# A change to a kernel

A Trainium2 kernel in raw Bass. Each change is traced through the code before it is run; then its result is given, and at the end why.

## The inputs

From the reference program:

~~~python
D_MODEL = 1024
BATCH = 1
SEQ = 512
DEPTH = 2
MEM_LEN = 256
EPS = 1e-6
SSM_HEADS = 16
SSM_HEAD_DIM = 64
D_SSM = SSM_HEADS * SSM_HEAD_DIM
SSM_GROUPS = 4
SSM_STATE = 128
SSM_CONV = 4
SSM_CHUNK = 128
CONV_CH = D_SSM + 2 * SSM_GROUPS * SSM_STATE
MLA_HEADS = 16
QK_NOPE = 64
QK_ROPE = 32
V_DIM = 64
Q_LORA = 384
KV_LORA = 256
D_ATTN = MLA_HEADS * V_DIM
ROPE_THETA = 10000.0
Q_BLOCK = 128
D_MIX = D_SSM + D_ATTN
_O1 = D_SSM
_O2 = _O1 + CONV_CH
_O3 = _O2 + SSM_HEADS
_O4 = _O3 + Q_LORA
_O5 = _O4 + KV_LORA
D_IN = _O5 + QK_ROPE
IN_SPLITS = (_O1, _O2, _O3, _O4, _O5)
MEM_HEADS = 4
MEM_HEAD_DIM = D_MODEL // MEM_HEADS
D_FF = 2816
FFN_CONV = 3
CTX_LEN = 256
GRID_W = 64
N_MIXERS = 3
HEAD_DIM = 64
N_HEADS = D_MODEL // HEAD_DIM
N_KV_HEADS = max(1, N_HEADS // 4)
NA_WIN_H = 8
NA_WIN_W = 16
NA_QCOLS = 16
NA_KCOLS = NA_QCOLS + NA_WIN_W
SWA_RADIUS = 128
D_FF_2 = ((8 * D_MODEL // 3 + 127) // 128) * 128
CONV_W = 3
RMS_EPS = 1e-6
NEG_INF = -1e30
def setup_inputs(seed=0):
    out = dict(first_inputs(seed))
    for name, value in second_inputs(seed + 1).items():
        if name != "x":
            out[name + "_2"] = value
    return out
def setup_inputs(seed=0):
    import zlib
    import numpy as np
    out = dict(_drawn_inputs(seed))
    spreads = {}
    factors = {'ssm_norm': 3.758,
     'q_norm': 4.401,
     'attn_out_norm': 3.351,
     'norm_mem_q': 8.0,
     'norm_mem_kv': 8.0,
     'norm_ffn': 3.464,
     'ffn_conv_b': 3.363,
     'g_attn_2': 8.0,
     'g_ffn_2': 6.501,
     'na_g_q_2': 8.0,
     'na_g_k_2': 8.0,
     'na_rpb_2': 6.698,
     'swa_g_q_2': 8.0,
     'swa_g_k_2': 8.0,
     'swa_sink_2': 8.0,
     'ffn_conv_b_2': 6.983}
    for name, (base, spread) in spreads.items():
        noise = np.random.default_rng([zlib.crc32(name.encode()), seed]).standard_normal(out[name].shape)
        drawn = base * np.exp(spread * noise) if base else spread * noise
        out[name] = jnp.asarray(drawn.astype(out[name].dtype))
    for name, factor in factors.items():
        out[name] = (out[name] * factor).astype(out[name].dtype)
    return out
~~~

## The kernel

This version passes the check below. Parts that the changes do not touch are left out, as marked.

~~~python
from contextlib import ExitStack
import numpy as np
import concourse.bass as bass
from concourse import mybir
F32 = mybir.dt.float32
F32R = mybir.dt.float32r
I32 = mybir.dt.int32
ALU = mybir.AluOpType
ACT = mybir.ActivationFunctionType
AX = mybir.AxisListType
P = 128
SEQ, CTX, DM = 512, 256, 1024
LAYERS = 2
KD = DM // P
QB = SEQ // P
EPS = 1e-6
SSM_HEADS, SSM_DIM, GROUPS, STATE = 16, 64, 4, 128
PER_GROUP = SSM_HEADS // GROUPS
XBC = (SSM_HEADS * SSM_DIM + 2 * GROUPS * STATE) // P
TAPS = 4
NOPE, ROPE, VD = 64, 32, 64
QL, KVL = 384 // P, 256 // P
MLA_HEADS, PAIRS = 16, 8
MEM = 256
MEM_HEADS = 4
FF = 2816 // P
FTAPS = 3
HEADS, HD, KV_HEADS = 16, 64, 4
# ... lines 29 to 69 left out
    at, tile, split, chunk = {}, 0, 0, 0
# ... lines 71 to 79 left out
    at, n = {}, 0
    def add(name, k):
        nonlocal n
        at[name] = n
# ... lines 84 to 100 left out
def build(nc, a_stream, a_x, a_mem, a_ctx, a_pos, a_cols, a_const, a_bias, a_mod, a_out):
    L, n_tiles = place_linears()
    COL, n_cols = columns()
    with ExitStack() as stack:
# ... lines 105 to 154 left out
        ps = stack.enter_context(nc.psum_tensor("ps", [P, 8, 512], F32))
        psf = ps[:, :, :].rearrange("p b n -> p (b n)")
        def cut(at, *shape, of=arena):
            n = int(np.prod(shape))
            assert at + n <= ARENA
            v = of[:, at:at + n]
            return v if len(shape) == 1 else v.rearrange(
                "p (" + " ".join("abc"[:len(shape)]) + ") -> p " + " ".join("abc"[:len(shape)]),
                **{k: s for k, s in zip("abc", shape)})
        def cut_parts(at, *shape):
            return cut(at, *shape, of=arena_parts)
        def K(name):
            return const[:, CONST_AT[name]:CONST_AT[name] + P]
        def col(key, i=0):
            return cols[:, bass.ds(COL[key] + i, 1)] if not isinstance(i, int) else cols[:, COL[key] + i:COL[key] + i + 1]
        ident, ones = K("ident"), K("ones")
        xbc = cut(0, XBC, SEQ)
        z = cut(8192, KD, SEQ)
        w_high, w_rest = cut_parts(18432, 2, TILE), cut_parts(20480, 2, TILE)
        small = cut(12288, SMALL, SEQ)
        qT = cut(15872, 4, SEQ)
        kT = cut(17920, 4, SEQ)
# ... lines 177 to 185 stand in the diff
            return spare[k // 4][0:16, k % 4, :]
        cbm = spare[0]
        btok = hc[:, 0:6, :].rearrange("p a b -> p (a b)").rearrange("p (g c n) -> p g c n", g=GROUPS, c=3)
        ecs, mdec = sq, conv
        cs_h = [prob[:, 0, 0:512], prob[:, 1, 0:512], probT[:, 0, 0:512], probT[:, 1, 0:512]]
        mod_tile = [spare[0][:, 0:2, :], spare[0][:, 2:4, :], sq[:, 0:2, :], sq[:, 2:4, :]]
        mod_acc = [ps[:, 5 + v, :] for v in range(2)]
        mod_whole = [spare[1][:, v, :] for v in range(2)]
        m_in = cut(14336, KD, MEM)
        m_h, m_rest = cut_parts(16384, KD, MEM), cut_parts(12288, KD, MEM)
        m_q = cut(4096, KD, SEQ)
        m_k = cut(8192, KD, MEM)
        m_v = cut(10240, 2, DM)
        glu = cut(0, FF, SEQ)
# ... lines 200 to 212 left out
        q2 = cut(0, KD, SEQ)
        k2 = cut(4096, KD, SEQ + CTX)
        v2 = cut(10240, 6, DM)
        v2_swa = cut(7168, 6, KV_HEADS * HD)
        qc2 = cut(16384, KD, CTX)
        v2_shifted = nc.alloc_sbuf_tensor_at("v2_shifted", [P, 3, DM], F32, offset=place["rstd"])
        na_prob = [quarters[:, 2 * s:2 * s + 2, :].rearrange("p a b -> p (a b)") for s in range(2)]
        na_probT = [cut(20480 + 1024 * s, 1024) for s in range(2)]
        swa_prob = [cut(8704 + 1024 * s, 1024) for s in range(2)]
        swa_probT = [cut(11264 + 1024 * s, 1024) for s in range(3)]
        bias_of = [t[:, :, :].rearrange("p a b -> p (a b)").rearrange("p (a b k) -> p a b k", a=2, b=QB) for t in (sq, conv)]
        S = {}
        for name in ("mem_in", "pos_in", "cols_in", "const_in", "tables_in", "ctx_in", "stored", "tile_used", "lin_free",
                     "sq_ready", "sq_added", "norm_mm", "mixed", "squared_gain", "final_done", "turned_sum", "spread", "var_ready", "std_ready", "newton", "rstd_ready", "normed", "modded",
                     "conv_base", "conv_tap", "xbc_ready", "silu_ready", "glu_ready",
                     "h_half", "h_ready", "raw_half", "raw_used", "tile_half", "half_ready", "rest_ready", "gh_ready", "g_ready", "ang", "trig", "rope_done", "kpe_mul", "kpe_ready", "q_proj", "q_evac", "k_evac", "v_evac", "o_evac",
# ... lines 229 to 238 stand in the diff
        mod_landed = [sem(f"mod_landed{i}") for i in range(MOD_TILES)]
        x_in = [sem(f"x_in{k}") for k in range(KD)]
        def wait(eng, name, value):
            if not isinstance(value, int) or value > 0:
                eng.wait_ge(S[name] if isinstance(name, str) else name, value)
        def repeat(eng, count, body, tail=False, head=1):
            for i in range(head if count > 2 else 1):
                body(i)
            if count == 2:
# ... lines 248 to 291 left out
        def pre_high_act(act, pre, ready, chunks):
            for k in chunks:
                for name, value in ready(k):
                    wait(act, name, value)
                act.activation(pre.high[k], x[:, k, :], ACT.Identity, scale=pre.gain_of(k)).then_inc(S["pre_high"], 1)
        def pre_rest_dve(dve, pre, chunks):
            for k in chunks:
                dve.wait_ge(S["pre_high"], pre.at + k + 1)
                dve.scalar_tensor_tensor(out=pre.rest[k], in0=x[:, k, :], scalar=pre.gain_of(k), in1=pre.high[k].bitcast(F32),
                                         op0=ALU.mult, op1=ALU.subtract).then_inc(S["pre_rest"], 1)
        def pre_scale_dve(dve, pre, lin, nm, to, name):
            dve.tensor_copy(rstd[:, :], nm.rows()).then_inc(S["pre_rows"], 1)
            dve.wait_ge(S["pre_rows"], pre.at // KD + 1)
# ... lines 305 to 307 left out
        def squares_act(act, nm, src, ready, chunks=None, before={}):
            for k in chunks or range(nm.n):
                if k in before:
                    before[k]()
                if k == 0:
                    wait(act, "norm_mm", nm.mm0)
                for name, value in ready(k):
                    wait(act, name, value)
                if k >= 4 and nm.adds:
                    act.wait_ge(S["sq_added"], nm.add0 + max(1, k - 4))
                elif k >= 4:
                    act.wait_ge(S["norm_mm"], nm.mm0 + k - 3)
                act.activation(sq[:, k % 4, :nm.w], src(k), ACT.Square).then_inc(S["sq_ready"], 1)
        def squares_pool(pool, nm, chunks=None):
# ... lines 322 to 329 left out
        def norm_pe(pe, nm, only=None):
            wait(pe, "std_ready", nm.i)
            wait(pe, "var_ready", nm.exact0)
            parts = [(std[:, :nm.w], "sq_added", nm.add0 + nm.adds)] if nm.adds else []
            parts += [(sq[:, k % 4, :nm.w], "sq_ready", nm.sq0 + k + 1) for k in range(nm.adds + bool(nm.adds), nm.n)]
            for n, (part, name, value) in enumerate(parts):
                if only and n not in only:
                    continue
                pe.wait_ge(S[name], value)
                if nm.turned is None:
                    mm = pe.matmul(ps[:, nm.bank, :nm.w], ones, part, start=n == 0, stop=n == len(parts) - 1)
                else:
                    c = nm.columns
                    weights = ones[:, 0:1] if c == 1 else pair_of_ones[:, n, :]
                    for t in range(nm.w // P):
                        at = (n * 4 + t) * c
                        mm = pe.matmul(ps[:, nm.bank, at:at + c], part[:, t * P:(t + 1) * P], weights, start=True, stop=True)
                mm.then_inc(S["norm_mm"], 1)
            assert len(parts) == nm.sums
# ... lines 349 to 360 left out
        def root_act(act, nm):
# ... lines 362 to 367 left out
            act.activation(root, total, ACT.Sqrt, bias=col("eps"), scale=1.0 / nm.features).then_inc(S["std_ready"], 1)
# ... lines 369 to 399 left out
        def scale_dve(dve, nm, src, gain_of, dst, chunks=None, ready=lambda k: ()):
            for k in chunks or range(nm.n):
                for name, value in ready(k):
                    wait(dve, name, value)
                dve.scalar_tensor_tensor(out=dst(k), in0=src(k), scalar=gain_of(k), in1=nm.rows(), op0=ALU.mult,
                                         op1=ALU.mult).then_inc(S["normed" if nm.counted else "final_done"], 1)
# ... lines 406 to 410 left out
        def split_dve(dve, nm, src, gain_of, high, rest, shift=None, moved=None, chunks=None, before=None, inverse=True):
# ... lines 412 to 414 left out
            def scale(k):
# ... lines 416 to 418 left out
            def leave(k):
                dve.wait_ge(S["half_ready"], nm.half0 + k + 1)
                to, top = rest(k), high(k).bitcast(F32)
                if moved:
                    ins = dve.tensor_tensor(to, moved(k), top, ALU.subtract)
                elif shift:
                    ins = dve.scalar_tensor_tensor(out=to, in0=slot(nm, k), scalar=shift(k), in1=top, op0=ALU.add,
                                                   op1=ALU.subtract)
                else:
                    ins = dve.tensor_tensor(to, slot(nm, k), top, ALU.subtract)
                ins.then_inc(S["rest_ready"], 1)
# ... lines 430 to 437 left out
        def high_act(act, nm, high, shift=None, moved=None, chunks=None):
            for k in chunks or range(nm.n):
                act.wait_ge(S["normed"], nm.normed0 + k + 1)
                to, of_ = high(k), slot(nm, k)
                if moved:
                    wait(act, "rest_ready", nm.half0 + k - 3)
                    act.activation(by_columns(moved(k), False), by_columns(of_, True), ACT.Identity, bias=shift(k))
                    act.activation(by_columns(to, False), by_columns(of_, True), ACT.Identity, bias=shift(k)).then_inc(S["half_ready"], 1)
                elif shift:
                    act.activation(to, of_, ACT.Identity, bias=shift(k)).then_inc(S["half_ready"], 1)
# ... lines 448 to 624 left out
        def linear_each(eng, lin, op, half=None, tail=False, head=1, ahead=0):
# ... lines 626 to 698 left out
        def heads_of(a):
            return slice(a * HD, (a + 1) * HD)
        def att_pe(pe, A, p, half, par, first, last, fill={}):
# ... lines 702 to 751 left out
        def att_dve(dve, A, p, half, par, first, last, then={}):
# ... lines 753 to 781 left out
        def att_act(act, A, p, half, par, first, last, then={}):
# ... lines 783 to 837 left out
        lat_high, lat_rest = lat_spaces[:QL + KVL], lat_spaces[QL + KVL:]
        mw_space = hc_parts[:, 0:6, :].rearrange("p a b -> p (a b)")
        SECTIONS = [(0, QL * P), (QL * P, 2 * QL * P), (2 * QL * P, (2 * QL + KVL) * P)]
        mw_high = [mw_space[:, 0:QL * P], mw_space[:, 2 * QL * P:3 * QL * P], rstd_parts[:, 0:KVL * P]]
        mw_rest = [mw_space[:, QL * P:2 * QL * P], mw_space[:, 3 * QL * P:4 * QL * P], rstd_parts[:, KVL * P:2 * KVL * P]]
# ... lines 843 to 868 left out
        def mla_project(pe, l, p, par):
# ... lines 870 to 890 left out
            def keys():
                pe.wait_ge(S["q_evac"], 2 * i + 1)
                if p >= FIRST_SPLIT:
# ... lines 894 to 897 left out
                    mm.then_inc(S["k_proj"], 1)
# ... lines 899 to 913 left out
        def mla_pe(pe, l):
            units = mla_units(l)
            first = U_MLA[l]
            pe.wait_ge(S["normed"], N[l]["kv"].done)
# ... lines 918 to 1013 left out
        def mla_act(act, l):
            units = mla_units(l)
            lin = L["mla", l]
            def evac_k(p):
                par = p % 2
                if p >= FIRST_SPLIT:
                    act.wait_ge(S["k_proj"], l * (PAIRS - FIRST_SPLIT) + p - FIRST_SPLIT + 1)
# ... lines 1021 to 1031 left out
            def exps(un):
# ... lines 1033 to 1035 left out
                act.activation(un.prob, un.scores, ACT.Exp, bias=nmax[:, un.c], accum_out=psum_of[:, un.c]).then_inc(S["p_done"], 1)
# ... lines 1037 to 1058 left out
        def mla_squares_pool(pool, nm, l):
# ... lines 1060 to 1069 left out
            for k in range(QL + KVL):
                pool.wait_ge(S["lat_high"], l * (QL + KVL) + k + 1)
                pool.tensor_tensor(lat_rest[k], small[:, k, :], lat_high[k].bitcast(F32), ALU.subtract).then_inc(S["lat_rest"], 1)
# ... lines 1073 to 1079 left out
        def rope_dve(dve):
# ... lines 1081 to 1085 left out
            def chain(ins):
                step[0] += 1
                ins.then_inc(S["ang"], 1)
# ... lines 1089 to 1118 left out
        def dt_act(act, l):
            a0, d0 = 9 * l, 15 * l
            def exponent():
# ... lines 1122 to 1126 left out
                act.activation(row_of(2), row_of(1), ACT.Exp, scale=-1.0).then_inc(S["dt_a"], 1)
                act.activation(decay_a[:, :], cols[r16, COL["a_log", l]:COL["a_log", l] + 1], ACT.Exp).then_inc(S["dt_a"], 1)
# ... lines 1129 to 1131 left out
            def ends():
                act.wait_ge(S["dt_d"], d0 + 14)
                for c in range(QB):
                    end = c * P + P - 1
                    act.activation(row_of(1)[:, c * P:(c + 1) * P], row_of(7)[:, c * P:(c + 1) * P], ACT.Exp, scale=-1.0,
                                   bias=row_of(7)[:, end:end + 1]).then_inc(S["dt_a"], 1)
            return exponent, log, ends
        def dt_dve(dve, l):
# ... lines 1140 to 1156 left out
            for c in range(QB):
                cc = slice(c * P, (c + 1) * P)
                after(10, lambda: dve.tensor_tensor_scan(row_of(7)[:, cc], ones[r16, :], row_of(2)[:, cc], 0.0, ALU.mult, ALU.add))
            dve.wait_ge(S["tcol"], l + 1)
            dve.tensor_copy(tcols[:, :, :], ps[:, 4, 0:192].rearrange("p (k n) -> p k n", k=3)).then_inc(S["dt_d"], 1)
        def dt_pe(pe, l):
            pe.wait_ge(S["dt_a"], 9 * (l + 1))
            for kind, row in enumerate((0, 7, 1)):
                for c in range(QB):
                    at = (kind * QB + c) * 16
                    mm = pe.transpose(ps[:, 4, at:at + 16], row_of(row)[:, c * P:(c + 1) * P], ident[r16, 0:16])
            mm.then_inc(S["tcol"], 1)
        def tcol(kind, c, h0, hn):
            return tcols[:, kind, :].rearrange("p (c h) -> p c h", h=16)[:, c, h0:h0 + hn]
        CC = slice(0, QB)
        def ssd_pe(pe, l):
            pe.wait_ge(S["xbc_ready"], XBC * (l + 1))
            for j in range(KD):
                if j >= 2:
                    pe.wait_ge(S["xd_evac"], l * KD + j - 1)
                for c in range(QB):
                    mm = pe.transpose(ps[:, j % 2, c * P:(c + 1) * P], xbc[:, j, c * P:(c + 1) * P], ident)
                mm.then_inc(S["xs_t"], 1)
            pe.wait_ge(S["o_evac"], MLA_HEADS * (l + 1))
            for g in range(GROUPS):
                if g >= 2:
                    pe.wait_ge(S["b_evac"], l * GROUPS + g - 1)
                for c in range(QB - 1):
                    mm = pe.transpose(ps[:, 2 + g % 2, c * P:(c + 1) * P], xbc[:, KD + g, c * P:(c + 1) * P], ident)
                mm.then_inc(S["b_t"], 1)
            for g in range(GROUPS):
                if g >= 2:
                    pe.wait_ge(S["cb_evac"], l * GROUPS + g - 1)
                for c in range(QB):
# ... lines 1191 to 1201 stand in the diff
                        pe.wait_ge(S["t_ready"], at)
# ... lines 1203 to 1235 stand in the diff
                act.activation(btok[:, g, :, :], ps[:, 2 + g % 2, 0:384].rearrange("p (c n) -> p c n", c=3), ACT.Copy)\
                   .then_inc(S["b_evac"], 1)
            root_act(act, N[l]["attn"])
            for g in range(GROUPS):
                at = l * SSM_HEADS + g * PER_GROUP
                if g > 0:
                    act.wait_ge(S["prev_step"], 5 * (l * GROUPS + g))
                for r in range(PER_GROUP):
# ... lines 1244 to 1258 stand in the diff
            attention_highs(act, l, GROUPS - 1)
        def attention_highs(act, l, g):
            for k in (2 * g, 2 * g + 1):
# ... lines 1262 to 1267 stand in the diff
            dve.wait_ge(S["dt_d"], 15 * (l + 1))
            for j in range(KD):
                dve.wait_ge(S["xs_t"], l * KD + j + 1)
                dve.tensor_tensor(xd[:, :, j * P:(j + 1) * P].rearrange("p c (h d) -> p c h d", h=2),
                                  ps[:, j % 2, :].rearrange("p (c h d) -> p c h d", c=QB, h=2),
                                  tcol(0, CC, 2 * j, 2).unsqueeze(3).to_broadcast([P, QB, 2, 64]), ALU.mult).then_inc(S["xd_evac"], 1)
            for g in range(GROUPS):
                dve.wait_ge(S["cb_done"], l * GROUPS + g + 1)
                dve.tensor_tensor(cbm[:, g, :].rearrange("p (c n) -> p c n", c=QB), ps[:, 4 + g % 2, :].rearrange("p (c n) -> p c n", c=QB),
                                  K("lower").unsqueeze(1).to_broadcast([P, QB, P]), ALU.mult).then_inc(S["cb_evac"], 1)
            for g in range(GROUPS):
# ... lines 1279 to 1316 stand in the diff
                for c in range(QB - 1):
                    ins = pool.tensor_tensor(xd2[:, c, :].rearrange("p (h d) -> p h d", h=4),
# ... lines 1319 to 1329 stand in the diff
                    act.wait_ge(S["xbc_ready"], l * XBC + i * 4 + (j - 3))
                act.activation(conv[:, j, :], ps[:, j, :], ACT.Identity, bias=col(("conv_b", l), m),
                               scale=col(("conv_w", l), m + (TAPS - 1) * XBC)).then_inc(S["conv_base"], 1)
                act.wait_ge(S["lin_free"], L["xbc", l].chunk0 + m + 1)
                act.activation(xbc[:, m, :], conv[:, j, :], ACT.Silu).then_inc(S["xbc_ready"], 1)
            linear_each(act, L["xbc", l], op, high)
        CB_FIRST = [l * (XBC + 2 * FF) for l in range(LAYERS)]
        CB_UP = [CB_FIRST[l] + XBC for l in range(LAYERS)]
# ... lines 1338 to 1340 left out
        at = 0
        for l in range(LAYERS):
            TAPS_AT["xbc", l] = at
# ... lines 1344 to 1349 left out
        def taps_dve(dve, lin, base0, taps0, width, taps, then=None, half=None, head=1):
            inner = len(taps) - 1
            def op(i, j, m):
                dve.wait_ge(S["conv_base"], base0 + m + 1)
                for n, (w, shift) in enumerate(taps):
                    if n:
                        dve.wait_ge(S["conv_tap"], taps0 + m * inner + n)
                    if shift > 0:
                        to, of = conv[:, j, shift:width], ps[:, j, 0:width - shift]
                    else:
                        to, of = conv[:, j, 0:width + shift], ps[:, j, -shift:width]
                    dve.scalar_tensor_tensor(out=to, in0=of, scalar=w(m), in1=to, op0=ALU.mult, op1=ALU.add)\
# ... lines 1362 to 1366 left out
        def up_act(act, lin, key_w, key_b, base_tap, pair0, width, down, then=None, head=1, pre=None):
            def op(i, j, m):
                if pre and isinstance(i, int) and i == 0 and j < 2:
                    act.wait_ge(S["pre_scaled"], pre.scaled + j + 1)
                if not (isinstance(i, int) and i == 0):
                    act.wait_ge(S["glu_ready"], pair0 + i * 2 + (j // 2 - 1))
                act.activation(conv[:, j, :width], ps[:, j, :width], ACT.Identity, bias=col(key_b, m),
                               scale=col(key_w, m + base_tap * 2 * FF)).then_inc(S["conv_base"], 1)
# ... lines 1375 to 1403 left out
        D_AT, at = {}, 0
# ... lines 1405 to 1457 left out
        def down_dve(dve, key, to, width, gate=None, then={}, split=False):
            lin = L[key]
            def add(half):
                for m in range(4 * half, 4 * half + 4):
                    if gate is None:
                        ins = dve.tensor_tensor(to[:, m, :], to[:, m, :], ps[:, m, :width], ALU.add)
                    else:
                        ins = dve.scalar_tensor_tensor(out=to[:, m, :], in0=ps[:, m, :width], scalar=gate(m), in1=to[:, m, :],
                                                       op0=ALU.mult, op1=ALU.add)
                    ins.then_inc(S["lin_free"], 1)
# ... lines 1468 to 1490 left out
        def residual_dve(dve, lin, to, width, gate=None, then=None, half=None):
            def op(i, j, m):
                if gate is None:
                    ins = dve.tensor_tensor(to[:, m, :], to[:, m, :], ps[:, j, :width], ALU.add)
                else:
                    ins = dve.scalar_tensor_tensor(out=to[:, m, :], in0=ps[:, j, :width], scalar=gate(m), in1=to[:, m, :],
                                                   op0=ALU.mult, op1=ALU.add)
                ins.then_inc(S["lin_free"], 1)
# ... lines 1499 to 1505 left out
        def mod_load(act, l, g, j):
            at = group_at(l, g)
            wait(act, "mod_step", at * STEPS + 4 * (j + 1) - STEPS)
            src = a_mod[l, g, j] if isinstance(g, int) else a_mod[l, bass.ds(g, 1), j].rearrange("g p n -> (g p) n")
            act.dma_start(mod_tile[j].rearrange("p a b -> p (a b)"), src).then_inc(mod_landed[j], 16)
        def mod_tile_dve(dve, l, g, j):
            at = group_at(l, g)
            dve.wait_ge(mod_landed[j], at * 16 + 16)
            for kk in range(2):
                for v in range(2):
                    n, k = 4 * j + 2 * kk + v, 2 * j + kk
                    part, last = mod_tile[j][:, kk, :], n >= STEPS - 2
                    wait(dve, "mod_step", at * STEPS + (n - 1))
                    if last:
                        wait(dve, "mod_summed", at)
                    if n < 2:
                        dve.tensor_scalar(mod_acc[v], part, cond[:, k, v:v + 1], None, ALU.mult).then_inc(S["mod_step"], 1)
                    else:
                        dve.scalar_tensor_tensor(out=mod_whole[v] if last else mod_acc[v], in0=part, scalar=cond[:, k, v:v + 1],
                                                 in1=mod_acc[v], op0=ALU.mult, op1=ALU.add).then_inc(S["mod_step"], 1)
        def mod_sum_pe(pe, l, g):
            at = group_at(l, g)
            pe.wait_ge(S["mod_step"], at * STEPS + STEPS)
# ... lines 1529 to 1532 left out
            mm.then_inc(S["mod_summed"], 1)
        def mod_add_dve(dve, l, g):
            at = group_at(l, g)
            dve.wait_ge(S["mod_summed"], at + 1)
            if isinstance(g, int):
                to, bias = mod[:, l, 4 * g:4 * g + 4, :], cols[:, COL["b_mod", l] + 4 * g:COL["b_mod", l] + 4 * g + 4]
            else:
                to, bias = mod[:, l, bass.ds(g * 4, 4), :], cols[:, bass.ds(g * 4 + COL["b_mod", l], 4)]
# ... lines 1541 to 1579 left out
        def copy_act(act, lin, to, width, func=ACT.Copy, scale=1.0, then={}, skip=0):
            def op(i, j, m):
                if skip and isinstance(m, int) and m < skip:
                    return
                if skip and isinstance(m, int) and m == skip:
                    act.wait_ge(S["lin_free"], lin.chunk0 + skip)
                act.activation(to(m), ps[:, j, :width], func, scale=scale).then_inc(S["lin_free"], 1)
# ... lines 1587 to 1632 left out
        def mem_pass(l):
            def units(p, half, par):
                out = []
                for hd in range(MEM_HEADS):
                    for b in range(QB):
                        qs = slice(b * P, (b + 1) * P)
                        out.append(dict(
# ... lines 1640 to 1642 left out
                            out=[(ps[:, 2 * (hd % 2) + c, qs],
                                  lambda kb, hd=hd, c=c: m_v[:, kb, hd * 256 + c * P:hd * 256 + (c + 1) * P]) for c in range(2)]))
# ... lines 1645 to 1661 left out
        N = []
        for l in range(LAYERS):
            N.append(dict(mix=Norm(KD, SEQ, DM, True, bank=5, tail=4 if l else 0, turned=4), q=Norm(QL, SEQ, QL * P, True, halves=False),
                          kv=Norm(KVL, SEQ, KVL * P, True, bank=5, halves=False),
                          attn=Norm(KD, SEQ, DM, True, bank=6, pooled=True, halves=False), ssm=Norm(KD, SEQ, DM, True, tail=0, turned=5),
# ... lines 1667 to 1680 left out
        QK_AT, at = {}, 0
# ... lines 1682 to 1697 left out
        def qk_act(act, key, width, scaled):
            q0 = QK_AT[key]
            scale, bias = (1.0, "hd_eps") if scaled else (1.0 / HD, "eps")
# ... lines 1701 to 1725 left out
        class Duo:
# ... lines 1727 to 1742 left out
            def cut(self, tiles, n):
                un = self.units[n]
                return tiles[n % len(tiles)][:, 0:un.step * len(un.heads)].rearrange("p (a k) -> p a k", a=len(un.heads))[:, :, 0:un.w]
# ... lines 1746 to 1753 left out
        def duo_pe(pe, D):
# ... lines 1755 to 1789 left out
            N = len(D.units)
# ... lines 1791 to 1804 left out
        def duo_exps_act(act, D, n):
# ... lines 1806 to 1809 left out
            for i, a in enumerate(un.heads):
                ins = act.activation(D.cut(D.prob, n)[:, i, :], D.scores(n)[:, i, :], ACT.Exp, bias=top2[:, un.block % 2, a:a + 1],
# ... lines 1812 to 1850 left out
        NA = Duo(U_NA, INV_NA, na_blocks(), na_prob, na_probT, "na_evac", [("lin_free", L["v", 0].chunk0 + 1)],
# ... lines 1852 to 1868 left out
        def na_dve(dve):
# ... lines 1870 to 1886 left out
            N = len(NA.units)
# ... lines 1888 to 1899 left out
        def na_act(act):
# ... lines 1901 to 1904 left out
            N = len(NA.units)
# ... lines 1906 to 1956 left out
        SWA = Duo(U_SWA, INV_SWA, swa_blocks(), swa_prob, swa_probT, "swa_evac",
# ... lines 1958 to 1961 left out
        def swa_dve(dve):
# ... lines 1963 to 1990 left out
            N, per = len(SWA.units), len(SWA.units) // PAIRS
# ... lines 1992 to 2001 left out
        def swa_act(act):
            def high_of_pair(p):
                o_high_act(act, O_SWA + p, "swa_evac", (p + 1) * SWA_UNITS, o_high[:, p, :], h[:, p, :])
            N, per = len(SWA.units), len(SWA.units) // PAIRS
            for n in range(N + 1):
                if n < N:
                    un = SWA.units[n]
                    duo_exps_act(act, SWA, n)
                    for a in un.heads:
                        ins = act.activation(esink[:, un.block % 2, a:a + 1], cols[:, COL["sink"] + 2 * un.of.p + a:COL["sink"] + 2 * un.of.p + a + 1],
# ... lines 2012 to 2020 left out
        def of(t, w=None):
            return (lambda k: t[:, k, :]) if w is None else (lambda k: t[:, k, 0:w])
# ... lines 2023 to 2179 left out
        def _(dve):
            for l in range(LAYERS):
# ... lines 2182 to 2192 left out
                taps_dve(dve, L["xbc", l], CB_FIRST[l], TAPS_AT["xbc", l], SEQ, conv_taps(l))
# ... lines 2194 to 2208 left out
                if l == 0:
                    dve.wait_ge(S["cond_ready"], 1)
# ... lines 2211 to 2229 left out
            dve.tensor_scalar(nsink[:, :], cols[:, COL["sink"]:COL["sink"] + HEADS], -1.0, None, ALU.mult).then_inc(S["nsink_ready"], 1)
            for l in range(LAYERS):
                n = N2[l]
                if l == 0:
                    def end(k):
# ... lines 2235 to 2271 left out
        def _(act):
# ... lines 2273 to 2276 left out
            act.dma_start(posi[:, :], a_pos.to_broadcast([P, SEQ])).then_inc(S["pos_in"], 16)
            def down_squares(nm, src, lin, at=12):
                return {at + k: lambda k=k: squares_act(act, nm, src, freed(lin), [k]) for k in range(4)}
            for l in range(LAYERS):
                n = N[l]
                if l == 0:
                    act.wait_ge(S["const_in"], 16)
                    act.activation(root_t[:, 0:1], ones[:, 0:1], ACT.Sqrt)
                    squares_act(act, n["mix"], X, lambda k: [(x_in[k], 16)])
                    first_high(act, L["small", l])
                    act.wait_ge(S["cols_in"], 16)
                else:
                    squares_act(act, n["mix"], X, freed(L["down", l - 1]), range(4, KD))
# ... lines 2290 to 2297 left out
                else:
                    copy_act(act, L["small", l], lambda m: small[:, m, :], SEQ, skip=2)
                xbc_act(act, l)
                def latent_q():
                    squares_act(act, n["q"], of(small), lambda k: ())
                def latent_kv():
                    root_act(act, n["q"])
                    squares_act(act, n["kv"], lambda k: small[:, QL + k, :], lambda k: ())
                exponent, log, ends = dt_act(act, l)
                copy_act(act, L["z", l], lambda m: z[:, m, :], SEQ, ACT.Silu,
# ... lines 2308 to 2314 stand in the diff
                    return lambda: squares_act(act, n["mkv"], of(m_in), lambda k: [("mem_in", 16 * (l + 1))], chunks)
                def residuals(*chunks):
                    return lambda: squares_act(act, n["mq"], X, freed(L["out", l]), chunks)
                def both(*work):
                    return lambda: [w() for w in work]
                def scan(*chunks):
                    return lambda: high_act(act, n["ssm"], of(z_high), chunks=chunks)
                highs(act, L["out", l], {
                    1: both(lambda: root_act(act, n["ssm"]), scan(0, 1, 2)), 2: scan(3, 4, 5), 3: scan(6, 7), 4: memory(*range(KD)),
# ... lines 2324 to 2335 left out
                def outputs(k):
                    squares_act(act, n["ffn"], X, freed(L["mo", l]), [k])
                    pre_high_act(act, PRE["up", l], freed(L["mo", l]), [k])
                highs(act, L["mo", l], {k: lambda k=k: outputs(k) for k in range(KD)})
# ... lines 2340 to 2500 left out
    half, rot = ROPE // 2, np.r_[ROPE // 2:ROPE, 0:ROPE // 2]
# ... lines 2502 to 2508 left out
        for at in (64, 96):
# ... lines 2510 to 2512 left out
        put(("xbc", l), tiles_of(w[:, o[0]:o[1]]))
# ... lines 2514 to 2556 left out
    at, n = columns()
# ... lines 2558 to 2601 left out
    half = HD // 2
# ... lines 2603 to 2613 left out
def pack_bias(rpb):
    t = np.arange(SEQ)
    row, col = by_columns(t)
# ... lines 2617 to 2650 left out
~~~

## The check

Each version is built for the chip and then run in the instruction-level simulator with its race detector on. The run must end, and the outputs must be finite and agree with the reference within bounds. A version can fail by a data race, a semaphore race, a deadlock, NaN or inf, wrong values, a read of memory that it has not written, or a refusal by the build. The simulator fills memory that was never written with NaN and refuses most reads of bytes that still belong to an earlier tile.

## Change 1, to the kernel above

~~~diff
--- before.py
+++ after.py
@@ -177,9 +177,9 @@
         vT = cut(19968, 2 * QB, V1)
         dt_raw = small[:, QL + KVL, :]
         xd = cut(12288, QB, 1024)
-        prevs = cut(16384, 3, 256)
+        prevs_of = [cut(20480, 3, 256), cut(16384, 3, 256)]
+        skip = cut(17920, 2, P)
         xd2 = cut(17152, 3, 256)
-        ytmp = cut(17920, SEQ)
         tcols = cut(22528, 3, 4 * 16)
         spare = [t[:, :, :].rearrange("p a b -> p (a b)").rearrange("p (g n) -> p g n", n=SEQ) for t in (ctx, hc)]
         def row_of(k):
@@ -229,10 +229,10 @@
                      "mla_inv", "mla_pn", "sc_done", "biased", "max_raw", "nm_ready", "p_done", "ri_ready", "pn_done", "pt_done",
                      "pt_ready", "pv_done", "dt_a", "dt_d", "tcol", "xs_t", "xd_evac", "xd2_ready", "b_t", "b_evac", "cb_done",
                      "cb_evac", "csb_done", "ecs_ready", "t_ready", "e_ready", "m_ready", "st_done", "prev_step",
-                     "cs_ready", "y_done", "y_evac", "yz_ready", "cond_ready", "mod_step", "mod_summed",
+                     "cs_ready", "y_done", "y_evac", "cond_ready", "mod_step", "mod_summed",
                      "mod_ready", "gain_ready", "qsq_ready", "qsq_mm", "qstd_ready", "qrstd_ready", "rot_mm",
                      "rot_cos", "rot_sin", "roped", "shifted", "inv_spread", "inv_row", "sink_exp", "sum_ready", "mo_evac", "na_evac", "swa_evac", "o_high", "o_rest", "mo_high",
-                     "k_proj", "lat_high", "lat_rest", "mw_high", "mw_rest", "pre_high", "pre_rest", "pre_rows", "pre_scaled", "nsink_ready"):
+                     "k_proj", "lat_high", "lat_rest", "mw_high", "mw_rest", "pre_high", "pre_rest", "pre_rows", "pre_scaled", "skip_ready", "nsink_ready"):
             S[name] = sem(name)
         landed = [sem(f"landed{i}") for i in range(RING)]
         bias_in = [sem(f"bias_in{i}") for i in range(2)]
@@ -1191,11 +1191,8 @@
                     cc = slice(c * P, (c + 1) * P)
                     mm = pe.matmul(ps[:, 4 + g % 2, cc], xbc[:, KD + g, cc], xbc[:, KD + GROUPS + g, cc], start=True, stop=True)
                 mm.then_inc(S["cb_done"], 1)
-            def decays(g):
-                if g == 0:
-                    pe.wait_ge(S["xd_evac"], KD * (l + 1))
-                    pe.wait_ge(S["b_evac"], GROUPS * (l + 1))
-                for r in range(PER_GROUP):
+            def decays(g, heads):
+                for r in heads:
                     if g > 0:
                         at = l * SSM_HEADS + (g - 1) * PER_GROUP + r + 1
                         pe.wait_ge(S["ecs_ready"], at)
@@ -1203,33 +1200,46 @@
                     hd = g * PER_GROUP + r
                     pe.matmul(ps[:, r, :], ident[r16, hd:hd + 1].to_broadcast([16, P]), row_of(7), start=True,
                               stop=True).then_inc(S["csb_done"], 1)
-            norm_pe(pe, N[l]["attn"])
-            decays(0)
-            for g in range(GROUPS):
-                pe.wait_ge(S["cb_evac"], GROUPS * (l + 1))
+            def states(g):
                 pe.wait_ge(S["xd2_ready"], l * GROUPS + g + 1)
                 if g > 0:
                     pe.wait_ge(S["prev_step"], 5 * (l * GROUPS + g))
                 for c in range(QB - 1):
                     mm = pe.matmul(ps[:, 4 + c // 2, c % 2 * 256:c % 2 * 256 + 256], btok[:, g, c, :], xd2[:, c, :], start=True, stop=True)
                 mm.then_inc(S["st_done"], 1)
+            def outputs(g, q):
+                prevs, j = prevs_of[g % 2], 2 * g + q
+                heads = [(half, 2 * q + half, g * PER_GROUP + 2 * q + half) for half in range(2)]
+                if g > 0:
+                    pe.wait_ge(S["y_evac"], l * KD + j - 1)
+                pe.wait_ge(S["skip_ready"], l * KD + j + 1)
+                for half in range(2):
+                    pe.matmul(ps[heads_of(half), 6 + q, :], skip[:, q, half * 64:half * 64 + 64], xbc[:, j, :], start=True, stop=False)
+                pe.wait_ge(S["prev_step"], 5 * (l * GROUPS + g + 1))
+                pe.wait_ge(S["m_ready"], l * SSM_HEADS + heads[1][2] + 1)
+                pe.wait_ge(S["cs_ready"], l * SSM_HEADS + heads[1][2] + 1)
+                for c in range(QB):
+                    cc = slice(c * P, (c + 1) * P)
+                    for half, r, hd in heads:
+                        mm = pe.matmul(ps[heads_of(half), 6 + q, cc], xd[:, c, hd * 64:hd * 64 + 64], mdec[:, r, cc], start=False, stop=False)
+                    for half, r, hd in heads if c else ():
+                        mm = pe.matmul(ps[heads_of(half), 6 + q, cc], prevs[:, c - 1, r * 64:r * 64 + 64], cs_h[r][:, cc],
+                                       start=False, stop=c == QB - 1)
+                mm.then_inc(S["y_done"], 1)
+            norm_pe(pe, N[l]["attn"])
+            pe.wait_ge(S["xd_evac"], KD * (l + 1))
+            pe.wait_ge(S["b_evac"], GROUPS * (l + 1))
+            decays(0, range(PER_GROUP))
+            pe.wait_ge(S["cb_evac"], GROUPS * (l + 1))
+            states(0)
+            for g in range(GROUPS):
                 if g + 1 < GROUPS:
-                    decays(g + 1)
-                pe.wait_ge(S["prev_step"], 5 * (l * GROUPS + g + 1))
-                for q in range(2):
-                    heads = [(half, 2 * q + half, g * PER_GROUP + 2 * q + half) for half in range(2)]
-                    pe.wait_ge(S["m_ready"], l * SSM_HEADS + heads[1][2] + 1)
-                    pe.wait_ge(S["cs_ready"], l * SSM_HEADS + heads[1][2] + 1)
-                    if g > 0:
-                        pe.wait_ge(S["y_evac"], l * KD + 2 * (g - 1) + q + 1)
-                    for c in range(QB):
-                        cc = slice(c * P, (c + 1) * P)
-                        for half, r, hd in heads:
-                            mm = pe.matmul(ps[heads_of(half), 6 + q, cc], xd[:, c, hd * 64:hd * 64 + 64], mdec[:, r, cc], start=True, stop=c == 0)
-                        for half, r, hd in heads if c else ():
-                            mm = pe.matmul(ps[heads_of(half), 6 + q, cc], prevs[:, c - 1, r * 64:r * 64 + 64], cs_h[r][:, cc],
-                                           start=False, stop=True)
-                    mm.then_inc(S["y_done"], 1)
+                    decays(g + 1, (0, 1))
+                outputs(g, 0)
+                if g + 1 < GROUPS:
+                    decays(g + 1, (2, 3))
+                    states(g + 1)
+                outputs(g, 1)
         def ssd_act(act, l):
             for g in range(GROUPS):
                 act.wait_ge(S["b_t"], l * GROUPS + g + 1)
@@ -1244,15 +1254,18 @@
                     act.wait_ge(S["csb_done"], at + r + 1)
                     if g > 0:
                         act.wait_ge(S["cs_ready"], at - PER_GROUP + r + 1)
-                        act.wait_ge(S["y_done"], l * KD + 2 * (g - 1) + r // 2 + 1)
                     act.activation(ecs[:, r, :], ps[:, r, :], ACT.Exp).then_inc(S["ecs_ready"], 1)
-                    for c in range(QB):
-                        cc = slice(c * P, (c + 1) * P)
-                        ins = act.activation(mdec[:, r, cc], ps[:, r, cc], ACT.Relu, bias=tcol(1, c, g * PER_GROUP + r, 1), scale=-1.0)
-                    ins.then_inc(S["t_ready"], 1)
-                for r in range(PER_GROUP):
-                    act.wait_ge(S["t_ready"], at + r + 1)
-                    act.activation(mdec[:, r, :], mdec[:, r, :], ACT.Exp, scale=-1.0).then_inc(S["e_ready"], 1)
+                for q in range(2):
+                    if g > 0:
+                        act.wait_ge(S["y_done"], l * KD + 2 * (g - 1) + q + 1)
+                    for r in (2 * q, 2 * q + 1):
+                        for c in range(QB):
+                            cc = slice(c * P, (c + 1) * P)
+                            ins = act.activation(mdec[:, r, cc], ps[:, r, cc], ACT.Relu, bias=tcol(1, c, g * PER_GROUP + r, 1), scale=-1.0)
+                        ins.then_inc(S["t_ready"], 1)
+                    for r in (2 * q, 2 * q + 1):
+                        act.wait_ge(S["t_ready"], at + r + 1)
+                        act.activation(mdec[:, r, :], mdec[:, r, :], ACT.Exp, scale=-1.0).then_inc(S["e_ready"], 1)
                 if g > 0:
                     attention_highs(act, l, g - 1)
             first_high(act, L["out", l])
@@ -1262,6 +1275,19 @@
                 act.wait_ge(S["y_evac"], l * KD + k + 1)
                 o_high_act(act, O_OUT[l] + k, "normed", N[l]["attn"].normed0 + k + 1, o_high[:, k, :], h[:, k, :])
         def ssd_dve(dve, l):
+            def previous(g):
+                at, p0, prevs = l * SSM_HEADS + g * PER_GROUP, 5 * (l * GROUPS + g), prevs_of[g % 2]
+                dve.wait_ge(S["st_done"], l * GROUPS + g + 1)
+                dve.wait_ge(S["ecs_ready"], at + PER_GROUP)
+                dve.tensor_copy(prevs[:, 0, :], ps[:, 4, 0:256]).then_inc(S["prev_step"], 1)
+                for c in (1, 2):
+                    dve.wait_ge(S["prev_step"], p0 + 2 * c - 1)
+                    end = c * P + P - 1
+                    dve.tensor_tensor(prevs[:, c, :].rearrange("p (r d) -> p r d", r=4), prevs[:, c - 1, :].rearrange("p (r d) -> p r d", r=4),
+                                      ecs[:, :, end:end + 1].to_broadcast([P, 4, 64]), ALU.mult).then_inc(S["prev_step"], 1)
+                    dve.wait_ge(S["prev_step"], p0 + 2 * c)
+                    dve.tensor_tensor(prevs[:, c, :], prevs[:, c, :], ps[:, 4 + c // 2, c % 2 * 256:c % 2 * 256 + 256], ALU.add)\
+                       .then_inc(S["prev_step"], 1)
             def rests_of(*chunks):
                 for k in chunks:
                     o_rest_dve(dve, O_OUT[l] + k, o_high[:, k, :], h_parts[:, k, :], h[:, k, :])
@@ -1279,38 +1305,29 @@
                 at = l * SSM_HEADS + g * PER_GROUP
                 if g == 0:
                     inverse_dve(dve, N[l]["attn"])
-                p0 = 5 * (l * GROUPS + g)
-                dve.wait_ge(S["st_done"], l * GROUPS + g + 1)
-                dve.wait_ge(S["ecs_ready"], at + PER_GROUP)
-                dve.tensor_copy(prevs[:, 0, :], ps[:, 4, 0:256]).then_inc(S["prev_step"], 1)
-                for c in (1, 2):
-                    dve.wait_ge(S["prev_step"], p0 + 2 * c - 1)
-                    end = c * P + P - 1
-                    dve.tensor_tensor(prevs[:, c, :].rearrange("p (r d) -> p r d", r=4), prevs[:, c - 1, :].rearrange("p (r d) -> p r d", r=4),
-                                      ecs[:, :, end:end + 1].to_broadcast([P, 4, 64]), ALU.mult).then_inc(S["prev_step"], 1)
-                    dve.wait_ge(S["prev_step"], p0 + 2 * c)
-                    dve.tensor_tensor(prevs[:, c, :], prevs[:, c, :], ps[:, 4 + c // 2, c % 2 * 256:c % 2 * 256 + 256], ALU.add)\
-                       .then_inc(S["prev_step"], 1)
-                for r in range(PER_GROUP):
-                    dve.wait_ge(S["e_ready"], at + r + 1)
-                    dve.tensor_tensor(mdec[:, r, :], mdec[:, r, :], cbm[:, g, :], ALU.mult).then_inc(S["m_ready"], 1)
-                scale_dve(dve, N[l]["attn"], of(h), lambda k: col(("attn_norm", l), k), of(h), chunks=(2 * g, 2 * g + 1))
+                if g == 0:
+                    previous(0)
+                for q in range(2):
+                    for r in (2 * q, 2 * q + 1):
+                        dve.wait_ge(S["e_ready"], at + r + 1)
+                        dve.tensor_tensor(mdec[:, r, :], mdec[:, r, :], cbm[:, g, :], ALU.mult).then_inc(S["m_ready"], 1)
+                    j = 2 * g + q
+                    if j >= 2:
+                        dve.wait_ge(S["y_done"], l * KD + j - 1)
+                    dve.tensor_scalar(skip[:, q, :], ident, col(("dskip", l), j), None, ALU.mult).then_inc(S["skip_ready"], 1)
+                    scale_dve(dve, N[l]["attn"], of(h), lambda k: col(("attn_norm", l), k), of(h), chunks=(j,))
                 if g > 0:
                     rests_of(2 * g - 2, 2 * g - 1)
                 for q in range(2):
                     j = 2 * g + q
-                    dve.wait_ge(S["y_done"], l * KD + j + 1)
-                    if j:
-                        dve.wait_ge(S["yz_ready"], l * KD + j)
-                    dve.scalar_tensor_tensor(out=ytmp, in0=xbc[:, j, :], scalar=col(("dskip", l), j), in1=ps[:, 6 + q, :],
-                                             op0=ALU.mult, op1=ALU.add).then_inc(S["y_evac"], 1)
-                    dve.wait_ge(S["y_evac"], l * KD + j + 1)
+                    if q and g + 1 < GROUPS:
+                        previous(g + 1)
                     if j == KD - 1:
                         rests_of(KD - 2, KD - 1)
-                    dve.tensor_tensor(z[:, j, :], z[:, j, :], ytmp, ALU.mult).then_inc(S["yz_ready"], 1)
+                    dve.wait_ge(S["y_done"], l * KD + j + 1)
+                    dve.tensor_tensor(z[:, j, :], z[:, j, :], ps[:, 6 + q, :], ALU.mult).then_inc(S["y_evac"], 1)
         def ssd_pool(pool, l):
-            for g in range(GROUPS):
-                at = l * SSM_HEADS + g * PER_GROUP
+            def weighted(g):
                 pool.wait_ge(S["xd_evac"], l * KD + 2 * g + 2)
                 if g > 0:
                     pool.wait_ge(S["st_done"], l * GROUPS + g)
@@ -1319,11 +1336,16 @@
                                              xd[:, c, g * 256:(g + 1) * 256].rearrange("p (h d) -> p h d", h=4),
                                              tcol(2, c, 4 * g, 4).unsqueeze(2).to_broadcast([P, 4, 64]), ALU.mult)
                 ins.then_inc(S["xd2_ready"], 1)
-                if g > 0:
-                    pool.wait_ge(S["y_done"], l * KD + 2 * g)
+            weighted(0)
+            for g in range(GROUPS):
+                at = l * SSM_HEADS + g * PER_GROUP
                 for r in range(PER_GROUP):
+                    if g > 0:
+                        pool.wait_ge(S["y_done"], l * KD + 2 * (g - 1) + r // 2 + 1)
                     pool.wait_ge(S["ecs_ready"], at + r + 1)
                     pool.tensor_tensor(cs_h[r], xbc[:, KD + GROUPS + g, :], ecs[:, r, :], ALU.mult).then_inc(S["cs_ready"], 1)
+                    if r == 1 and g + 1 < GROUPS:
+                        weighted(g + 1)
         def xbc_act(act, l):
             def op(i, j, m):
                 if not (isinstance(i, int) and i == 0):
@@ -2308,7 +2330,7 @@
                          then={0: latent_q, 1: latent_kv, 2: lambda: root_act(act, n["kv"]), 3: exponent, 4: log, 6: ends})
                 mla_act(act, l)
                 ssd_act(act, l)
-                squares_act(act, n["ssm"], of(z), lambda k: [("yz_ready", l * KD + k + 1), ("cs_ready", (l + 1) * SSM_HEADS),
+                squares_act(act, n["ssm"], of(z), lambda k: [("y_evac", l * KD + k + 1), ("cs_ready", (l + 1) * SSM_HEADS),
                                                              ("prev_step", 5 * (l + 1) * GROUPS)])
                 act.dma_start(m_in[:, :, :], a_mem).then_inc(S["mem_in"], 16)
                 def memory(*chunks):
~~~

### Trace

1. The diff, in order.
 - Layout: `prevs` becomes `prevs_of` (arena 20480..21248 and 16384..17152). `skip` takes 17920..18176 and `ytmp` (17920..18432) goes.
 - Semaphores: `yz_ready` goes, `skip_ready` comes.
 - `ssd_pe`: `decays(g, heads)`, `states(g)`, `outputs(g, q)`; a diagonal matmul opens bank 6+q; new interleaving.
 - `ssd_act`: all four `ecs` first, then `mdec` in pairs, each pair behind `y_done`.
 - `ssd_dve`: `previous(g)` moved to the preceding group's q=1, `skip` written, the last product reads PSUM and increments `y_evac`, and `rests_of(KD-2, KD-1)` now stands before it.
 - `ssd_pool`: `weighted(g+1)` after r=1; `y_done` per head.
 - The ssm squares wait on `y_evac`.

2. Do the new buffers overlap something live? `xd` is 12288..16384, `prevs_of[1]` 16384..17152, `xd2` 17152..17920, `skip` 17920..18176, `tcols` from 22528. `prevs_of[0]` lies under `w_rest` (20480 onwards), and `V1` is left out, so `vT` may reach it. The first write is in `previous(0)`, behind `dve.wait_ge(S["st_done"], ...)`. That increment rides a matmul issued after all MLA and z matmuls, and the Trainium skill says matmuls complete in program order, so older PE reads are over. At the end, `first_high(act, L["out", l])` follows ACT's g=3 wait for `y_done` 6, by which time outputs(2,1), the last reader of `prevs_of[0]`, is done. Closed.

3. Is `prevs_of` reused too early? Group 2 writes slot 0 after `st_done` 3. PE order is outputs(0,0), states(1), outputs(0,1), outputs(1,0), states(2), outputs(1,1). `st_done` 3 therefore follows outputs(0,1). Slot 1 for g=3 waits for `st_done` 4, after outputs(1,1). Closed.

4. Does the diagonal matmul compute the skip term? `skip[:, q, half*64:half*64+64]` is [128, 64], `xbc[:, j, :]` is [128, 512], and the output is 64 partitions of one bank: `dskip` times the same row of `xbc`. The value is right. `start=True` clears the whole bank on the two quadrants of that half only, so the halves do not clear each other. Later matmuls use `start=False` on columns whose bits the opening matmul set, so they add. The last c=3 matmul of each half has `stop=True`. Closed.

5. Is bank 6+q free for it? For j≥2 it waits `y_evac` to l*8+j-1, the evacuation of j-2. For j=0, bank 6 held the attention norm. `skip_ready` 1 comes after `inverse_dve`, `previous(0)` and two `mdec` products, and the root precedes `ecs` on ACT. `skip` slot q is rewritten after `y_done` j-1, the matmuls of j-2. Closed.

6. Do the early trips run? For l=0, PE does decays(0), states(0) (`st_done` 1) and decays(1, (0,1)), then outputs(0,0) waits for `skip_ready` 1, `prev_step` 5, `m_ready` 2 and `cs_ready` 2. DVE does previous(0), `m_ready` 1-2, skip 0, `m_ready` 3-4, skip 1. Pool gives `cs_ready` 1-2, then weighted(1) behind `st_done` 1, then `cs_ready` 3-4. PE gives `y_done` 1, decays(1, (2,3)), and states(1) with `xd2_ready` 2 and `prev_step` 5. DVE multiplies z for j=0 (`y_evac` 1), and previous(1) needs `st_done` 2 and `ecs_ready` 8. ACT computes the four g=1 `ecs` before waiting on `y_done`, needing `csb_done` 8 and `cs_ready` 1..4. All are met. Then outputs(0,1) gives `y_done` 2 and DVE makes `y_evac` 2. No cycle.

7. A middle trip, g=2. ACT waits for `y_done` 3 and 4 before the two `mdec` pairs, which outputs(1,0) and (1,1) give. Its `attention_highs(act, l, 1)` needs `y_evac` 3 and 4, produced at the end of DVE's g=1. DVE's `rests_of(2, 3)` at g=2 therefore finds its highs obtainable. Closed.

8. The last trip, g=3, l=0. DVE has done the `mdec` products, the scales of chunks 6 and 7, and `rests_of(4, 5)`. At q=0, j=6, it waits for `y_done` 7, multiplies, and `y_evac` becomes 7. At q=1, j=7, the condition `q and g + 1 < GROUPS` is false. Then:
 `if j == KD - 1: rests_of(KD - 2, KD - 1)`
 and only after it
 `dve.tensor_tensor(z[:, j, :], z[:, j, :], ps[:, 6 + q, :], ALU.mult).then_inc(S["y_evac"], 1)`.
 Does `rests_of(7)` need something behind `y_evac` 8? It reads `o_high[:, 7, :]`, which ACT writes in `attention_highs(act, l, GROUPS - 1)`: for k=7 `act.wait_ge(S["y_evac"], l * KD + k + 1)` asks for 8, and `o_high_act` follows. `y_evac` is then 7, and its eighth increment is the product queued on DVE behind `rests_of`.

9. Does `o_rest_dve` really wait for ACT? Its body is left out. It is passed the index `O_OUT[l] + k`, the one `o_high_act` uses, and subtracts a tile ACT writes. Without a wait the version before the change would have an unordered cross-engine write and read, and that version passes the race detector. So a wait on the high of k=7 must be present. Before the change, `y_evac` 8 was incremented by the `scalar_tensor_tensor` into `ytmp`, ahead of `rests_of`, so ACT could proceed; merging the two operations moved the increment behind it.

10. Can anything else release it? No other printed instruction increments `y_evac`. k=6 needs only 7 and passes. k=7 leaves ACT waiting on DVE and DVE waiting on ACT. PE can finish outputs(3,1), but `y_done` 8 wakes neither.

11. Remaining places. Pool overwrites `cs_h[r]` after `y_done` 2(g-1)+r//2+1, its readers. `xd2` is rewritten after `st_done` g. Banks 4 and 5 are rewritten after `prev_step` 5g. The ssm squares into `sq` keep their waits for `cs_ready` and `prev_step`. No race appears before the stall.

12. Weighing: buffers, accumulation and the early trips hold. The cycle in steps 8 to 10 depends on no timing and is met in layer 0 at j=7. An unseen element is the wait inside `o_rest_dve`, which the race-free earlier version requires. The forecast is a deadlock between ACT and DVE.

Verdict before the run: it deadlocks (chance of passing: 3 in 100).

### Result

The version deadlocked.

~~~text
DeadlockException: Deadlock detected!
simulate(): machine quiescent with 42 timeline(s) still parked — deadlock:
  core 0 I-18090: parked on SemWait { wait: SyncWait { sync_type: semaphore, id: 200, ant_name: Some("o_high"), wait_mode: sem_ge_imm, wait_value: Some(8), wait_reg: None }, receive_overhead_ns: 7 }
  core 0 I-2117: parked on SemWait { wait: SyncWait { sync_type: semaphore, id: 201, ant_name: Some("o_rest"), wait_mode: sem_ge_imm, wait_value: Some(8), wait_reg: None }, receive_overhead_ns: 29 }
~~~

## Trying a fix

Steps 8 to 10 found this: the message's parked `o_high` 8 is the high of k=7, held behind `y_evac` 8; the `o_rest` 8 wait starves behind it. The repair lets the last product increment `y_evac` before `rests_of(KD - 2, KD - 1)`.

~~~diff
--- before.py
+++ after.py
@@ -1323,8 +1323,8 @@
                     if q and g + 1 < GROUPS:
                         previous(g + 1)
+                    dve.wait_ge(S["y_done"], l * KD + j + 1)
+                    dve.tensor_tensor(z[:, j, :], z[:, j, :], ps[:, 6 + q, :], ALU.mult).then_inc(S["y_evac"], 1)
                     if j == KD - 1:
                         rests_of(KD - 2, KD - 1)
-                    dve.wait_ge(S["y_done"], l * KD + j + 1)
-                    dve.tensor_tensor(z[:, j, :], z[:, j, :], ps[:, 6 + q, :], ALU.mult).then_inc(S["y_evac"], 1)
         def ssd_pool(pool, l):
             def weighted(g):
~~~

The last product needs only `y_done` 8, which PE supplies without the rests, so `y_evac` 8 releases ACT's high of k=7 and then DVE's rest. No count, buffer or space total changes. The remaining risk is a fault hidden past the stall, the whole of layer 1 included. The seven earlier products ran without complaint, so passing is likely. Chance of passing: 87 in 100.

The patched version passed the check.

The pass confirms that the stall is gone and that layer 1 and the reuse of `prevs_of[0]` hold in the simulator; the patched version was not run on a chip. The message names neither an engine nor `y_evac`, and that its `o_high` 8 is the high of k=7 rests on the left-out lines that set `O_OUT` and on the left-out bodies of `o_high_act` and `o_rest_dve`. The pass after this one reordering bears that reading out. The patch cures the fault with one reordering and keeps the merged product. It gives up the chance for the rest of chunk 6 to run before `y_done` 8, which the kernel before the change did not have either. No other printed place needs mending.

## Why change 1 failed

An in-order queue cannot wait for something that needs its own later increment. That order is read from the code, while the message shows only the parked waits for `o_high` 8 and `o_rest` 8; the Trainium skill calls the VectorE queue strict FIFO and lists unsatisfiable waits as a cause of hangs, so a chip would hang too (not run). Before the change, the `ytmp` instruction incremented `y_evac` ahead of `rests_of`, and this protected the last chunk.

The trace in hindsight. The forecast was right, and by the real cause. Steps 8 and 10 decided it, and they hold. Step 9 rested on the left-out body of `o_rest_dve` and inferred its wait from the race-free earlier version; the message bears that inference out. The stop in layer 0 with no earlier fault agrees with the early and middle trips of steps 6 and 7. The pass of the patched version shows that the new accumulation, `prevs_of` and `skip` hold under the check. The trace named no second fault, and none showed.

To carry over. When two instructions on one queue are merged and a semaphore increment moves to the later position, check every wait formerly between them, in the last iteration's special branch too, for one that needs that increment, directly or by a chain through another engine.
